# A change to a kernel

A Trainium2 kernel in raw Bass. Each change is traced through the code before it is run; then its result is given, and at the end why.

## The inputs

From the reference program:

~~~python
D_MODEL = 1024
BATCH = 1
SEQ = 256
DEPTH = 2
HEAD_DIM = 64
N_HEADS = 4
MIX_WIDTH = N_HEADS * HEAD_DIM
N_BRANCH = 4
NORM_EPS = 1e-6
MASK_VALUE = -1e30
SB_QBLOCK = 128
RWKV_DECAY_LORA = 64
RWKV_AAA_LORA = 64
RWKV_MV_LORA = 32
RWKV_GATE_LORA = 128
RWKV_GN_EPS = 64e-5
MOBA_BLOCK = 256
MOBA_TOPK = 3
MOBA_QCHUNK = 32
ROPE_THETA = 500000.0
ROPE_DIM = HEAD_DIM // 4
HGRN_CHUNK = 16
D_FF = -(-(8 * D_MODEL) // (3 * 256)) * 256
SB_COLS = 3 * MIX_WIDTH
RWKV_COLS = 3 * MIX_WIDTH + RWKV_DECAY_LORA + RWKV_AAA_LORA + RWKV_GATE_LORA
MOBA_COLS = 3 * MIX_WIDTH
HGRN_COLS = 4 * MIX_WIDTH
SB_OFF = 0
RWKV_OFF = SB_OFF + SB_COLS
MOBA_OFF = RWKV_OFF + RWKV_COLS
HGRN_OFF = MOBA_OFF + MOBA_COLS
GATE_OFF = HGRN_OFF + HGRN_COLS
IN_COLS = GATE_OFF + N_BRANCH * D_MODEL
DEPTH_2 = 1
GRID_W = 64
CTX_LEN = 256
MLA_HEADS = 8
QK_NOPE = 128
QK_ROPE = 64
V_DIM = 128
Q_LORA = 384
KV_LORA = 256
ROPE_BASE = 10000.0
ROPE_PAIRS = QK_ROPE // 4
Q_BLOCK = 128
ML_HEADS = 4
def setup_inputs(seed=0):
    out = dict(first_inputs(seed))
    for name, value in second_inputs(seed + 1).items():
        if name != "x":
            out[name + "_2"] = value
    return out
def setup_inputs(seed=0):
    import zlib
    import numpy as np
    out = dict(_drawn_inputs(seed))
    spreads = {}
    factors = {'rwkv_k_k': 5.491,
     'rwkv_gn_w': 5.96,
     'rwkv_gn_b': 6.034,
     'rwkv_v0': 5.82,
     'hgrn_gn_g': 6.109,
     'final_g': 2.674,
     'ctx_2': 3.308,
     'b_mod_2': 3.99,
     'norm1_2': 8.0,
     'q_norm_2': 8.0,
     'w_uq_2': 3.894,
     'kv_norm_2': 8.0,
     'conv_b_2': 8.0,
     'ml_norm_2': 8.0,
     'ml_skip_2': 8.0,
     'norm2_2': 8.0,
     'final_norm_2': 2.803}
    for name, (base, spread) in spreads.items():
        noise = np.random.default_rng([zlib.crc32(name.encode()), seed]).standard_normal(out[name].shape)
        drawn = base * np.exp(spread * noise) if base else spread * noise
        out[name] = jnp.asarray(drawn.astype(out[name].dtype))
    for name, factor in factors.items():
        out[name] = (out[name] * factor).astype(out[name].dtype)
    return out
~~~

## The kernel

This version passes the check below. Parts that the changes do not touch are left out, as marked.

~~~python
from contextlib import ExitStack
import numpy as np
import concourse.bass as bass
from concourse import mybir
ALU = mybir.AluOpType
ACT = mybir.ActivationFunctionType
F32 = mybir.dt.float32
I32 = mybir.dt.int32
U32 = mybir.dt.uint32
AX = mybir.AxisListType.X
L = 2
DFF = 2816
KI = 8
NEG = -1.0e30
EPS = 1e-6
GN_EPS = 64e-5
EM05 = float(np.exp(-0.5))
IN1 = 7680
IN2 = 4800
SLOT = 4096
NSLOT = 3
def constants():
# ... lines 23 to 25 left out
    parts = {}
# ... lines 27 to 73 left out
    col = np.tile(np.arange(64, dtype=np.float32), 4)
# ... lines 75 to 105 left out
        arrays.append(np.ascontiguousarray(np.concatenate([parts[k] for k in names], 1)))
    return arrays, off
CST_GROUPS = [["ident", "ones", "misc", "ge", "rmask"],
# ... lines 109 to 115 left out
def col_offsets():
    off, n = {}, 0
    for l in range(L):
        for k, w in COLS1:
            off[(k, l)] = n
            n += w
    for k, w in COLS2:
        off[k] = n
        n += w
    return off, n
class Queue:
    def __init__(self, name, sem, chained):
        self.name, self.sem, self.chained = name, sem, chained
        self.items, self.count, self.seen = [], 0, {}
        self.t = None
    def wait(self, *tokens):
        for tok in tokens:
            if tok is None:
                continue
            sem, val = tok
            if self.seen.get(id(sem), 0) >= val:
                continue
            self.seen[id(sem)] = val
            self.items.append(("wait", sem, val))
    def op(self, fn, *deps, sem=None, inc=1, signal=True):
        self.wait(*deps)
        if self.chained:
            self.wait(self.t)
        if not signal:
            self.items.append(("op", fn, None, 0))
            return None
        if sem is None:
            self.count += 1
            self.items.append(("op", fn, self.sem, 1))
            self.t = (self.sem, self.count)
            return self.t
        self.items.append(("op", fn, sem, inc))
        return None
    def play(self, eng):
        for it in self.items:
            if it[0] == "wait":
                eng.wait_ge(it[1], it[2])
            else:
                ins = it[1](eng)
                if it[2] is not None:
                    ins.then_inc(it[2], it[3])
class Bank:
    def __init__(self, tile):
        self.tile, self.free = tile, None
class Slot:
    def __init__(self, tile, sem):
        self.tile, self.sem, self.n, self.free = tile, sem, 0, None
def build(nc, a, outs, coff, ooff, ocols):
    with ExitStack() as ctx:
        sem = lambda n: ctx.enter_context(nc.semaphore(n))
        PE = Queue("pe", sem("s_pe"), False)
        V = Queue("v", sem("s_v"), True)
        A = Queue("a", sem("s_a"), True)
        G = Queue("g", sem("s_g"), True)
        SP = Queue("sp", sem("s_sp"), False)
        engines = [PE, V, A, G]
        cst0 = ctx.enter_context(nc.sbuf_tensor("cst0", list(a["cst0"].shape), F32))
        col = ctx.enter_context(nc.sbuf_tensor("col", [128, ocols], F32))
        ring = ctx.enter_context(nc.sbuf_tensor("ring", [128, NSLOT, SLOT], F32))
        ARENA = 43248
        LOW = 15456
        RLEN = ARENA - LOW
        low = ctx.enter_context(nc.sbuf_tensor("low", [128, LOW], F32))
        with nc.sbuf_tensor("high", [128, RLEN], F32) as high:
            pass
        rarena = ctx.enter_context(nc.sbuf_tensor("rarena", [128, RLEN], mybir.dt.float32r))
        banks = [Bank(ctx.enter_context(nc.psum_tensor(f"ps{i}", [128, 512], F32))) for i in range(8)]
# ... lines 188 to 190 left out
        place = {"top": 0}
        def alloc(*shape):
            n = int(np.prod(shape))
            o = place["top"]
            if o < LOW < o + n:
                o = LOW
            place["top"] = o + n
            place["max"] = max(place.get("max", 0), place["top"])
            assert place["top"] <= ARENA, (place["top"], ARENA)
            ap = low[:, o:o + n] if o < LOW else high[:, o - LOW:o - LOW + n]
            if len(shape) == 2:
                ap = ap.rearrange("p (a b) -> p a b", a=shape[0])
            if len(shape) == 3:
                ap = ap.rearrange("p (a b c) -> p a b c", a=shape[0], b=shape[1])
            if len(shape) == 4:
                ap = ap.rearrange("p (a b c d) -> p a b c d", a=shape[0], b=shape[1], c=shape[2])
            return ap
        rplace = {"top": 0}
        def ralloc(*shape):
            n = int(np.prod(shape))
            o = rplace["top"]
            rplace["top"] += n
            assert o + n <= RLEN and place["top"] <= LOW, (o + n, place["top"])
            ap = rarena[:, o:o + n].bitcast(F32)
            if len(shape) == 2:
                ap = ap.rearrange("p (a b) -> p a b", a=shape[0])
            return ap
        def barrier():
            now = [e.t for e in engines]
            for e in engines:
                e.wait(*now)
        def free_to(mark):
            barrier()
            place["top"] = mark
            rplace["top"] = 0
        turn = {"m": 0, "p": 0}
        MB, PB = [0, 1, 2, 3, 4], [5, 6, 7]
        def bank(kind="m"):
            which = MB if kind == "m" else PB
            b = banks[which[turn[kind] % len(which)]]
            turn[kind] += 1
            return b
        def load(srcs, n=None):
            s = slots.pop(0)
            slots.append(s)
            for dst, src in srcs(s.tile):
                SP.op(lambda e, d=dst, r=src: e.dma_start(d, r), s.free, sem=s.sem, inc=16)
                s.n += 16
            s.ready = (s.sem, s.n)
            return s
        def mms(lst, *deps):
            PE.wait(*deps)
            for i, (o, l, r, st, sp) in enumerate(lst):
                last = i == len(lst) - 1
                PE.op(lambda e, o=o, l=l, r=r, st=st, sp=sp: e.matmul(o, l, r, start=st, stop=sp),
                      signal=last)
            return PE.t
        def tps(lst, *deps):
            PE.wait(*deps)
            for i, (o, x) in enumerate(lst):
                k = x.shape[0]
                PE.op(lambda e, o=o, x=x, k=k: e.transpose(o, x, c("ident")[0:k, 0:k]), signal=(i == len(lst) - 1))
            return PE.t
        def group(out, pairs):
            n = len(pairs)
            return [(out, l, r, i == 0, i == n - 1) for i, (l, r) in enumerate(pairs)]
        def tt(q, out, x, y, op, *deps):
            return q.op(lambda e: e.tensor_tensor(out, x, y, op), *deps)
        def ts(q, out, x, s1, s2, op0, op1, *deps):
            if s2 is None:
                return q.op(lambda e: e.tensor_scalar(out, x, s1, None, op0), *deps)
            return q.op(lambda e: e.tensor_scalar(out, x, s1, s2, op0, op1), *deps)
        def stt(out, x, s, y, op0, op1, *deps):
            return V.op(lambda e: e.scalar_tensor_tensor(out=out, in0=x, scalar=s, in1=y, op0=op0, op1=op1), *deps)
        def cp(q, out, x, *deps):
            if q is A:
                return q.op(lambda e: e.activation(out, x, ACT.Copy), *deps)
            return q.op(lambda e: e.tensor_copy(out, x), *deps)
        def act(out, x, f, *deps, scale=1.0, bias=None, accum=None):
            def go(e):
                kw = {}
                if bias is not None:
                    kw["bias"] = bias
                if accum is not None:
                    kw["accum_out"] = accum
                return e.activation(out, x, f, scale=scale, **kw)
            return A.op(go, *deps)
        def sigmoid(out, x, *deps, bias=None, scale=1.0):
            tok = act(out, x, ACT.Exp, *deps, scale=-scale, bias=bias)
            ts(V, out, out, 1.0, None, ALU.add, None, tok)
            V.op(lambda e: e.reciprocal(out, out))
            return tok
        def half_tanh(out, x, *deps, bias=None):
            return act(out, x, ACT.Tanh, *deps, scale=0.5, bias=bias)
        def memset(q, out, v, *deps):
            return q.op(lambda e: e.memset(out, v), *deps)
        def c(name, i=None, w=128):
            g, o, n = coff[name]
            if i is None:
                return cst[g][:, o:o + n]
            return cst[g][:, o + i * w:o + (i + 1) * w]
        def pc(key, i=0, n=1):
            return col[:, ooff[key] + i:ooff[key] + i + n]
        misc = lambda i: c("misc")[:, i:i + 1]
        npar = {"n": 0}
        def par(dst, src):
            A.items.append(("op", lambda e: e.dma_start(dst, src), s_par, 16))
            npar["n"] += 16
        x = alloc(8, 256)
        mod = alloc(48, 2)
        cc = alloc(8, 2)
        cst = [cst0, None, None]
# ... lines 303 to 306 left out
        bg = alloc(16)
        top_2 = place["top"]
        cst[1] = alloc(a["cst1"].shape[1])
        par(cst[1], a["cst1"])
# ... lines 311 to 334 left out
        mrow = alloc(512)
        top_p = place["top"]
        x_tok = alloc(2, 1024)
        par(x_tok, a["x"].rearrange("b (t p) d -> p (b t) d", p=128))
        par_tok = (s_par, npar["n"])
        for e in engines:
            e.wait(par_tok)
        memset(V, lb[:, 0, :], 0.0)
        tt(V, dl, pc(("hgrn_lb_logits", 1), 0, 2), pc(("hgrn_lb_logits", 0), 0, 2), ALU.subtract)
        act(lb[:, 1, :], dl, ACT.Sigmoid, V.t)
        ts(V, oml, lb, -1.0, 1.0, ALU.mult, ALU.add, A.t)
        ts(V, noml, oml, -1.0, None, ALU.mult, None)
        ts(V, hv0, pc("rwkv_v0", 0, 2), 0.5, None, ALU.mult, None)
        for l in range(L):
            ts(V, ha0[:, l, :], pc(("rwkv_a0", l), 0, 2), 0.5, None, ALU.mult, None)
            ts(V, hgn[:, l, :], pc(("hgrn_gn_g", l), 0, 2), 0.5, None, ALU.mult, None)
            ts(V, oka[:, l, :], pc(("rwkv_k_a", l), 0, 2), -1.0, 1.0, ALU.mult, ALU.add)
        memset(V, mrow, 0.0)
        for z, k_ in enumerate(("c_2", "c_ctx_2")):
            sigmoid(cc[:, :, z], pc(k_, 0, 8))
            tt(V, cc[:, :, z], cc[:, :, z], pc(k_, 0, 8), ALU.mult)
        for t in range(2):
            for h in range(2):
                b = bank()
                bt = b.tile[:, :].rearrange("p (a n) -> p a n", a=4)
                tps([(bt[:, i, :], x_tok[:, t, (4 * h + i) * 128:(4 * h + i + 1) * 128]) for i in range(4)], b.free)
                b.free = cp(A, x[:, 4 * h:4 * h + 4, 128 * t:128 * t + 128], bt, PE.t)
        free_to(top_p)
        fr = lambda ap: ap.bitcast(mybir.dt.float32r)
        def split(hi, lo, src, *deps):
            cp(A, fr(hi), src, *deps)
            return tt(V, fr(lo), src, hi, ALU.subtract, A.t, *deps)
        def split_new(src, n, N):
            hi, lo = ralloc(n, N), ralloc(n, N)
            for i in range(0, n, 2):
                w_ = min(2, n - i)
                split(hi[:, i:i + w_, :], lo[:, i:i + w_, :], src[:, i:i + w_, :], V.t)
            return hi, lo
        def mms3(out, lst, start, stop, *deps):
            n = len(lst)
            return mms([(out, fr(l), fr(r), start and i == 0 and j == 0, stop and i == n - 1 and j == 2)
                        for i, (wh, wl, xh, xl) in enumerate(lst)
                        for j, (l, r) in enumerate(((wh, xh), (wh, xl), (wl, xh)))], *deps)
        class Split:
            def __init__(self, n):
                self.buf = [ralloc(2, 2048) for _ in range(n)]
                self.free = [None] * n
                self.n = n
            def run(self, jobs):
                for _ in self.steps(jobs):
                    pass
            def steps(self, jobs):
                ready = {}
                for m in range(len(jobs) + 2):
                    if m < len(jobs):
                        slot, off, w_, _ = jobs[m]
                        s, bf = slot(), self.buf[m % self.n]
                        ready[m] = s.free = split(bf[:, 0, 0:w_], bf[:, 1, 0:w_], s.tile[:, off:off + w_], s.ready,
                                                  self.free[m % self.n])
                    if m >= 2:
                        j = m - 2
                        w_, bf = jobs[j][2], self.buf[j % self.n]
                        jobs[j][3](bf[:, 0, 0:w_], bf[:, 1, 0:w_], ready[j])
                        self.free[j % self.n] = PE.t
                    yield
        def norm(dst, src, n, N, gcol, D, eps, *deps, g2=None, shift=None, sq=None):
            sq = alloc(n, N) if sq is None else sq
            rs = alloc(N)
            act(sq, src, ACT.Square, *deps)
            b = bank()
            mms(group(b.tile[:, 0:N], [(c("ones"), sq[:, i, :]) for i in range(n)]), A.t, b.free)
            act(rs, b.tile[:, 0:N], ACT.Ln, PE.t, scale=1.0 / D, bias=misc(eps))
            b.free = A.t
            act(rs, rs, ACT.Exp, scale=-0.5)
            for i in range(n):
                stt(dst[:, i, :], src[:, i, :], gcol[:, i:i + 1], rs, ALU.mult, ALU.mult, A.t)
                if shift is not None:
                    ts(V, dst[:, i, :], dst[:, i, :], g2[:, i:i + 1], shift[:, i:i + 1], ALU.mult, ALU.add)
            return V.t
        def wtile(name, view, c0, w):
            K = view.shape[0]
            k = K // 128
            s = load(lambda t: [(t[:, 0:k * w].rearrange("p (k n) -> p k n", k=k),
                                 view[:, c0:c0 + w].rearrange("(k p) n -> p k n", p=128))])
            return s, s.tile[:, 0:k * w].rearrange("p (k n) -> p k n", k=k)
        def proj_c(s, w, hT, widths, c0, N, sink, *deps, kind="p", last=True):
            k = w.shape[1]
            o = c0
            for i, m in enumerate(widths):
                b = bank(kind)
                mms(group(b.tile[0:m, 0:N], [(w[:, j, o:o + m], hT[:, j, 0:N]) for j in range(k)]),
                    s.ready, b.free, *deps)
                s.free = PE.t
                b.free = sink(i, b.tile[0:m, 0:N], PE.t)
                o += m
        def proj_t(s, w, hT, t, c0, n, sink, *deps, kind="p"):
            k = w.shape[1]
            b = bank(kind)
            mms(group(b.tile[:, 0:n], [(hT[:, j, 128 * t:128 * t + 128], w[:, j, c0:c0 + n]) for j in range(k)]),
                s.ready, b.free, *deps)
            s.free = PE.t
            b.free = sink(b.tile[:, 0:n], PE.t)
        def run(mixers, fill, rate):
            due = 0.0
            while mixers or fill:
                for gx in list(mixers) or [None]:
                    if gx is not None and next(gx, "end") == "end":
                        mixers.remove(gx)
                    due += rate
                    while due >= 1 and fill:
                        due -= 1
                        if next(fill[0], "end") == "end":
                            fill.pop(0)
        def mod_gen():
            cc_t = V.t
            for g3 in range(3):
                b = bank("p")
                PE.wait(b.free)
                for kq in range(4):
                    s = load(lambda t: [(t.rearrange("p (k n) -> p k n", k=2),
                                         a["w_mod_2"][0][256 * kq:256 * kq + 256, 2048 * g3:2048 * g3 + 2048]
                                         .rearrange("(k p) n -> p k n", p=128))])
# ... lines 457 to 467 left out
                for j in range(4):
                    m0 = 4 * (4 * g3 + j)
                    b.free = tt(V, mod[:, m0:m0 + 4, :], tv[:, :, j, :],
                                pc("b_mod_2", m0, 4).unsqueeze(2).to_broadcast([128, 4, 2]), ALU.add, PE.t)
                yield
        def layer(l):
            top = place["top"]
            h = alloc(8, 256)
            gates = alloc(8, 256)
            ys = [alloc(2, 256) for _ in range(3)]
            norm(h, x, 8, 256, pc(("norm1_g", l), 0, 8), 1024, 1, sq=gates)
            hready = V.t
            W = a["w_in"][l]
# ... lines 481 to 488 left out
            hf = alloc(2, 256)
            hi = alloc(2, 256)
            hg = alloc(2, 256)
            mark = place["top"]
            rp = alloc(8, 257)
            memset(V, rp[:, :, 0:1], 0.0)
            evr = lambda o: (lambda i, p, t: cp(A if i % 2 else V, rp[:, o + i, 1:257], p, t))
            for ch in range(2):
                s, w = wtile("w_in", W, 768 + 512 * ch, 512)
                proj_c(s, w, h, [128] * 4, 0, 256, evr(4 * ch), hready)
            rp_t = (V.t, A.t)
            def units(c0, w, parts):
                s, wt = wtile("w_in", W, c0, w)
                late = None
                o = 0
                for kind, n, sink in parts:
                    b = bank("p")
                    if kind == "c":
# ... lines 507 to 519 left out
                    s.free = mms(lst[4:8])
                    def late(b=b, out=out, sink=sink, t=PE.t):
                        b.free = sink(out, t)
                    yield
                late()
            def gate_gen(n, buf):
                for ch in range(2):
                    yield from units(3584 + 1024 * n + 512 * ch, 512, [
                        ("c", 128, lambda p, t, i=i: half_tanh(buf[:, 4 * ch + i, :], p, t)) for i in range(4)])
# ... lines 529 to 541 left out
            def branch_tile(n):
                return load(lambda t: [(t[:, 0:2048].rearrange("p (k n) -> p k n", k=2),
                                        a["w_branch"][l, n].rearrange("(k p) n -> p k n", p=128))])
# ... lines 545 to 588 left out
            def moba_gen():
                P = alloc(4, 384)
                rq = P.rearrange("p a b -> p (a b)")[:, 0:1024].rearrange("p (a n) -> p a n", a=4)
                PT = alloc(4, 384)
# ... lines 593 to 601 left out
                for hd in range(4):
# ... lines 603 to 633 left out
                    yield
            def group_norm(y, dst, eps, mean, tmp):
                yv = y.rearrange("p a b -> p (a b)").rearrange("p (g d) -> p g d", d=64)
                tv = tmp.rearrange("p a b -> p (a b)").rearrange("p (g d) -> p g d", d=64)
# ... lines 638 to 648 left out
            def hgrn_gen():
# ... lines 650 to 652 left out
                E = alloc(2, 2, 256)
                ST = alloc(8, 128)
# ... lines 655 to 744 left out
            def rwkv_gen():
# ... lines 746 to 844 left out
                AR = alloc(2, 2, 2, 128)
                KB = alloc(2, 2, 256)
# ... lines 847 to 890 left out
                D = rflat[:, 0:1024].rearrange("p (a n) -> p a n", a=8)
                DT = rflat[:, 1024:2048].rearrange("p (a n) -> p a n", a=8)
                X = ene.rearrange("p a b -> p (a b)").rearrange("p (a n) -> p a n", a=8)
                LT = lambda n: M4[:, n, 0:128]
# ... lines 895 to 924 left out
                S = alloc(2, 2, 64)
                Wt = alloc(256)
                U = alloc(256)
                y = alloc(2, 256)
                byq = lambda z: z.rearrange("p (i q d) -> p i q d", q=2, d=64)
                for t in range(2):
                    for q in range(2):
                        b = bank()
                        lst = []
                        for i in range(2):
                            hd, po, n = 2 * i + q, 64 * q, 4 * t + 2 * i + q
                            prs = [(M4[:, n, 256:384], Vt[:, t, 64 * hd:64 * hd + 64])]
                            if t:
                                prs.append((AR[po:po + 64, i, t, 0, :], S[po:po + 64, 1, i, :]))
                            lst += group(b.tile[:, 64 * i:64 * i + 64], prs)
                        mms(lst, V.t, kb_t, b.free)
# ... lines 941 to 947 left out
                    for q in range(2):
                        b = bank()
                        lst = []
                        for i in range(2):
# ... lines 952 to 954 left out
                            if t:
                                prs.append((AR[po:po + 64, i, t, 1, :], S[po:po + 64, 1, i, :]))
                            lst += group(b.tile[:, 64 * i:64 * i + 64], prs)
                        mms(lst, V.t, b.free)
# ... lines 959 to 980 left out
                for i in range(2):
                    ts(V, ys[1][:, i, :], bt[:, i, :], pc(("rwkv_gn_w", l), i), pc(("rwkv_gn_b", l), i), ALU.mult,
                       ALU.add, PE.t)
                b.free = V.t
# ... lines 985 to 987 left out
            def silu_sink(i, p, t):
                tok = half_tanh(hg[:, i, :], p, t)
                return stt(hg[:, i, :], hg[:, i, :], 1.0, p, ALU.add, ALU.mult, tok)
            def proj_gen():
                ev = lambda q, dst, sc=1.0: (lambda p, t: act(dst, p, ACT.Copy, t, scale=sc) if q is A
                                             else cp(V, dst, p, t))
                yield from units(2560, 512, [("c", 0, ev(A, hq[:, i, :])) for i in range(2)] +
                                 [("c", 0, lambda p, t, i=i: sigmoid(hf[:, i, :], p, t)) for i in range(2)])
                yield from units(3072, 512, [(t, 256, ev(A, hi[:, t, :])) for t in range(2)] +
                                 [("c", 0, lambda p, t, i=i: silu_sink(i, p, t)) for i in range(2)])
                yield from units(0, 512, [("c", 0, ev(A, sqk[:, i, :], 0.125 if i < 2 else 1.0)) for i in range(4)])
                yield from units(512, 256, [(t, 256, ev(A, sv[:, t, :])) for t in range(2)])
                yield from units(1792, 512, [("c", 0, ev(A, mqk[:, i, :], 0.125 if i < 2 else 1.0)) for i in range(4)])
                yield from units(2304, 256, [(t, 256, ev(A, mv[:, t, :])) for t in range(2)])
            run([rwkv_gen()], [proj_gen(), gate_gen(1, mg), gate_gen(0, gates)] + ([mod_gen()] if l == 0 else []),
                1.6 if l == 0 else 1.4)
            s = branch_tile(1)
            branch(1, None, True, s, s.tile[:, 0:2048].rearrange("p (k n) -> p k n", k=2), 0)
            free_to(mark)
            gx2 = [gates] + [alloc(8, 256) for _ in range(2)]
            hh_t = sqk_t = sv_t = m_t = None
            run([hgrn_gen(), sb_gen(), moba_gen()], [gate_gen(n, g_) for n, g_ in zip((2, 3), gx2[1:])], 0.9)
            for n, g_ in zip((0, 2, 3), gx2):
                s = branch_tile(n)
                branch(n, g_, False, s, s.tile[:, 0:2048].rearrange("p (k n) -> p k n", k=2), 0)
            mg_t = V.t
            for half in range(2):
                s, w = wtile("w_out", a["w_out"][l], 512 * half, 512)
                proj_c(s, w, mg, [128] * 4, 0, 256,
                       lambda i, p, t, half=half: stt(x[:, 4 * half + i, :], p, 0.5, x[:, 4 * half + i, :], ALU.mult,
                                                      ALU.add, t),
                       mg_t)
            free_to(top)
            h = alloc(8, 256)
            wb = Split(3)
            norm(h, x, 8, 256, pc(("norm2_g", l), 0, 8), 1024, 1,
                 sq=h)
            hh, hl = split_new(h, 8, 256)
            ach, acl = ralloc(22, 256), ralloc(22, 256)
            tmp = alloc(2, 2, 256)
            used = [None, None]
            jobs = []
            for ch in range(11):
                held = {}
                def slot(ch=ch, held=held):
                    if not held:
                        held["s"] = load(lambda t: [
                            (t.rearrange("p (z k n) -> p z k n", z=2, k=8)[:, z],
                             a[nm][l][:, 256 * ch:256 * ch + 256].rearrange("(k p) n -> p k n", p=128))
                            for z, nm in enumerate(("w_ffn_gate", "w_ffn_up"))])
                    return held["s"]
                def use(z, wh, wl, rd, ch=ch, held=held):
                    wh, wl = (q.rearrange("p (k n) -> p k n", k=8) for q in (wh, wl))
                    if z == 0:
                        held["b"] = [bank(), bank()]
                    for i in range(2):
                        b = held["b"][i]
                        t = mms3(b.tile[:, 256 * z:256 * z + 256],
                                 [(wh[:, j, 128 * i:128 * i + 128], wl[:, j, 128 * i:128 * i + 128], hh[:, j, :],
                                   hl[:, j, :]) for j in range(8)], True, True, rd, b.free)
                        n = 2 * ch + i
                        if z == 0:
                            b.free = held[i] = act(tmp[:, 0, i, :], b.tile[:, 0:256], ACT.Silu, t, used[i])
                        else:
                            tv = tmp[:, 1, i, :]
                            b.free = tt(V, tv, tmp[:, 0, i, :], b.tile[:, 256:512], ALU.mult, t, held[i])
                            used[i] = b.free
                            cp(A, fr(ach[:, n, :]), tv, V.t)
                            tt(V, fr(acl[:, n, :]), tv, ach[:, n, :], ALU.subtract, A.t)
                for z in range(2):
                    jobs.append((slot, 2048 * z, 2048, lambda wh, wl, rd, z=z, use=use: use(z, wh, wl, rd)))
            for half in range(2):
                for kc in range(3):
                    nk = 8 if kc < 2 else 6
                    held = {}
                    def slot(kc=kc, nk=nk, half=half, held=held):
                        if not held:
                            held["s"] = load(lambda t: [(
                                t[:, 0:nk * 512].rearrange("p (k n) -> p k n", k=nk),
                                a["w_ffn_down"][l][1024 * kc:1024 * kc + 128 * nk, 512 * half:512 * half + 512]
                                .rearrange("(k p) n -> p k n", p=128))])
                        return held["s"]
                    for k0 in range(0, nk, 4):
                        kn_ = min(4, nk - k0)
                        def use(wh, wl, rd, k0=8 * kc + k0, kn_=kn_, half=half):
                            wh, wl = (q.rearrange("p (k n) -> p k n", k=kn_) for q in (wh, wl))
                            bs = [banks[i] for i in ((0, 1, 2, 3), (4, 5, 6, 7))[half]]
                            dep = (V.t, A.t) if k0 == 0 else ()
                            for m in range(4):
                                t = mms3(bs[m].tile[:, 0:256],
                                         [(wh[:, j, 128 * m:128 * m + 128], wl[:, j, 128 * m:128 * m + 128],
                                           ach[:, k0 + j, :], acl[:, k0 + j, :]) for j in range(kn_)],
                                         k0 == 0, k0 + kn_ == 22, rd, bs[m].free if k0 == 0 else None, *dep)
                                i = 4 * half + m
                                if k0 + kn_ == 22:
                                    bs[m].free = tt(V, x[:, i, :], x[:, i, :], bs[m].tile[:, 0:256], ALU.add, t)
                        jobs.append((slot, 512 * k0, 512 * kn_, use))
            wb.run(jobs)
            free_to(top)
        for l in range(L):
            layer(l)
        xn = alloc(8, 256)
        norm(xn, x, 8, 256, pc("final_g", 0, 8), 1024, 1, V.t)
        cp(V, x, xn)
        free_to(top_2)
        cst[2] = alloc(a["cst2"].shape[1])
        npar["n"] += 16
        A.op(lambda e: e.dma_start(cst[2], a["cst2"]), sem=s_par, inc=16)
        for e in engines:
            e.wait((s_par, npar["n"]))
        sc1 = alloc(8, 2)
        sc2 = alloc(8)
        ts(V, sc1, mod[:, 8:16, :], 1.0, None, ALU.add, None)
        ts(V, sc2, mod[:, 32:40, 0], 1.0, None, ALU.add, None)
        mark_h = place["top"]
        ymla = alloc(8, 256)
        xm = alloc(8, 2, 260)
        sgz = alloc(8, 256)
        ql = alloc(3, 256)
        kvl = alloc(2, 512)
        kpe = alloc(512)
        qn = alloc(3, 256)
        xc = alloc(8, 512)
        mark_a = mark_l = place["top"]
        hc = alloc(8, 512)
        gtm = alloc(2, 256)
        mark_c = place["top"]
        ctxT = alloc(8, 256)
        ct = alloc(2, 1024)
        A.op(lambda e: e.dma_start(ct, a["ctx_2"].rearrange("b (t p) d -> p (b t) d", p=128)), sem=s_par, inc=16)
        npar["n"] += 16
        ct_tok = (s_par, npar["n"])
        for t in range(2):
            for h in range(2):
                b = bank()
                bt = b.tile[:, :].rearrange("p (a n) -> p a n", a=4)
                tps([(bt[:, i, :], ct[:, t, (4 * h + i) * 128:(4 * h + i + 1) * 128]) for i in range(4)], b.free, ct_tok)
                b.free = cp(A, ctxT[:, 4 * h:4 * h + 4, 128 * t:128 * t + 128], bt, PE.t)
        norm(hc[:, :, 0:256], ctxT, 8, 256, pc("norm1_2", 0, 8), 1024, 1, V.t, g2=sc1[:, :, 1], shift=mod[:, 0:8, 1])
        norm(hc[:, :, 256:512], x, 8, 256, pc("norm1_2", 0, 8), 1024, 1, V.t, g2=sc1[:, :, 0], shift=mod[:, 0:8, 0])
        free_to(mark_c)
        lat = hc[:, :, 256:512]
        hc_t = V.t
        W2 = a["w_in_2"][0]
        memset(V, xm[:, :, :, 0:2], 0.0)
        memset(V, xm[:, :, :, 258:260], 0.0)
        s, w = wtile("w_in_2", W2, 0, 384)
        proj_c(s, w, lat, [128] * 3, 0, 256, lambda i, p, t: cp(A, ql[:, i, :], p, t), hc_t)
        s, w = wtile("w_in_2", W2, 384, 320)
        proj_c(s, w, hc, [128, 128, 64], 0, 512,
               lambda i, p, t: cp(A, kvl[:, i, :] if i < 2 else kpe[0:64, :], p, t))
        for half in range(2):
            s, w = wtile("w_in_2", W2, 704 + 512 * half, 512)
            proj_c(s, w, hc, [128] * 4, 0, 512, lambda i, p, t, half=half: cp(
                V, xm[:, 4 * half + i, :, 2:258], p.rearrange("p (a n) -> p a n", a=2), t))
        for half in range(2):
            s, w = wtile("w_in_2", W2, 1728 + 512 * half, 512)
            proj_c(s, w, lat, [128] * 4, 0, 256, lambda i, p, t, half=half: act(sgz[:, 4 * half + i, :], p, ACT.Sigmoid, t))
        for half in range(2):
            s, w = wtile("w_in_2", W2, 2752 + 512 * half, 512)
            proj_c(s, w, lat, [128] * 4, 0, 256, lambda i, p, t, half=half: act(ymla[:, 4 * half + i, :], p, ACT.Sigmoid, t))
        gused = [None, None]
        for half in range(2):
            s, w = wtile("w_in_2", W2, 3776 + 512 * half, 512)
            def gsink(i, p, t, half=half):
                tok = act(gtm[:, i % 2, :], p, ACT.Sigmoid, t, gused[i % 2])
                gused[i % 2] = tt(V, sgz[:, 4 * half + i, :], sgz[:, 4 * half + i, :], gtm[:, i % 2, :], ALU.mult, tok)
                return tok
            proj_c(s, w, lat, [128] * 4, 0, 256, gsink)
        free_to(mark_l)
        kvn = alloc(2, 512)
        qnope = alloc(8, 256)
        qpe = alloc(8, 256)
        qr = alloc(8, 256)
        norm(qn, ql, 3, 256, pc("q_norm_2", 0, 3), 384, 1, sq=qr[:, 0:3, :])
        norm(kvn, kvl, 2, 512, pc("kv_norm_2", 0, 2), 256, 1,
             sq=qr[:, 4:8, :].rearrange("p a b -> p (a b)").rearrange("p (a b) -> p a b", a=2))
        nt = V.t
        kn = alloc(8, 512)
        vm = alloc(4, 1024)
        for ch in range(2):
            s, w = wtile("w_uq", a["w_uq_2"][0], 768 * ch, 768)
            for hh in range(4):
                hd = 4 * ch + hh
                proj_c(s, w, qn, [128, 64], 192 * hh, 256,
                       lambda i, p, t, hd=hd: cp(A, qnope[:, hd, :] if i == 0 else qpe[0:64, hd, :], p, t), nt)
        qpe_t = A.t
        for ch in range(2):
            s, w = wtile("w_ukv", a["w_ukv_2"][0], 1024 * ch, 1024)
            for hh in range(4):
                hd = 4 * ch + hh
                proj_c(s, w, kvn, [128], 256 * hh, 512, lambda i, p, t, hd=hd: cp(A, kn[:, hd, :], p, t), nt)
            for st in range(4):
                b = bank("p")
# ... lines 1182 to 1197 left out
        b = bank()
        mms([(b.tile[0:64, 0:256], c("arot")[0:64, 0:64], kpe[0:64, 256:512], True, True)], qpe_t, b.free)
        kr = alloc(256)
        b.free = tt(V, kr[0:64, :], b.tile[0:64, 0:256], c("asin")[0:64, :], ALU.mult, PE.t)
        tt(V, kpe[0:64, 256:512], kpe[0:64, 256:512], c("acos")[0:64, :], ALU.mult)
        tt(V, kpe[0:64, 256:512], kpe[0:64, 256:512], kr[0:64, :], ALU.add)
        pe_t = (V.t, A.t)
        SCL = float((128 + 64) ** -0.5)
        def mla_gen(first, step, own):
            P = alloc(2, 512)
            PT = alloc(4, 256)
            st = alloc(2, 3)
            pt_used = None
            for hd in range(first, 8, step):
                for t in range(2):
                    b = own[t]
                    mms(group(b.tile[:, :], [(qnope[:, hd, 128 * t:128 * t + 128], kn[:, hd, :]),
                                             (qpe[0:64, hd, 128 * t:128 * t + 128], kpe[0:64, :])]), b.free, *pe_t)
                    b.made = PE.t
                yield
# ... lines 1218 to 1240 left out
                yield
                b.free = tt(V, ymla[:, hd, :], ymla[:, hd, :], b.tile[:, 0:256], ALU.mult, pt_used)
        def conv_gen():
            for i in range(8):
                src = lambda o: xm[:, i, :, o:o + 256]
                d = xc[:, i, :].rearrange("p (a n) -> p a n", a=2)
                ts(V, d, src(0), pc("conv_w_2", i), pc("conv_b_2", i), ALU.mult, ALU.add)
                for o in range(1, 5):
                    stt(d, src(o), pc("conv_w_2", 8 * o + i), d, ALU.mult, ALU.add)
                    if o % 2:
                        yield
        run([mla_gen(q, 3, banks[2 * q:2 * q + 2]) for q in range(3)] + [conv_gen()], [], 0)
        free_to(mark_a)
        qT = alloc(8, 512)
        kT = alloc(8, 512)
        v1 = alloc(4, 4, 257)
        for i in range(0, 8, 4):
            xc_t = act(xc[:, i:i + 4, :], xc[:, i:i + 4, :], ACT.Silu)
        mark_b = place["top"]
        BD = alloc(3, 8, 128)
        vT = alloc(8, 512)
        bd_t = {}
        for z, nm in ((2, "w_vblk_2"), (0, "w_qblk_2"), (1, "w_kblk_2")):
            for i in range(8):
                bd_t[z, i] = tt(V, BD[:, z, i, :].rearrange("p (n k) -> p n k", k=4),
                                pc(nm, 4 * i, 4).unsqueeze(1).to_broadcast([128, 32, 4]),
                                c("bd").rearrange("p (n k) -> p n k", k=4), ALU.mult)
        for z, dst in ((2, vT), (0, qT), (1, kT)):
            for i in range(8):
                b = bank()
                rhs = xc[:, i, :] if z < 2 else xm[:, i, :, 2:258]
                o = b.tile[:, :] if z < 2 else b.tile[:, :].rearrange("p (a n) -> p a n", a=2)
                mms([(o, BD[:, z, i, :], rhs, True, True)], bd_t[z, i], None if z == 2 else xc_t, b.free)
# ... lines 1274 to 1290 left out
        b.free = cp(V, gt, b.tile[:, 0:64].rearrange("p (t n) -> p t n", t=4), PE.t)
# ... lines 1292 to 1296 left out
        XT = alloc(2, 8, 4)
# ... lines 1298 to 1308 left out
        for d in range(2):
            bi, bf = bank(), bank()
            order = [0, 1, 2, 3] if d == 0 else [1, 0, 3, 2]
            R = c("ident") if d == 0 else c("flip")
# ... lines 1313 to 1334 left out
        b.free = cp(V, g_nat, b.tile[:, 0:32].rearrange("p (a n) -> p a n", n=4), PE.t)
        def stat(d, kind, nat):
            if d == 0:
                return XT[:, 0, {"g": 0, "M": 4, "cum": 6}[kind] + nat, :]
            if kind == "g":
                return g_nat[:, [1, 0, 3, 2][nat], :]
            return g_nat[:, {"M": 4, "cum": 6}[kind] + 1 - nat, :]
# ... lines 1342 to 1344 left out
        act(em_, em_, ACT.Exp, V.t, scale=-1.0)
# ... lines 1346 to 1348 left out
        SC = alloc(2, 4, 256)
        sc_made, sc_used = [None, None], [None, None]
        def head_gen(d, par_):
            bcol = alloc(2, 128)
            Mb = alloc(256)
            AE = alloc(4, 256)
# ... lines 1355 to 1402 left out
        run([head_gen(d, par_) for par_ in range(2) for d in range(2)], [], 0)
# ... lines 1404 to 1409 left out
        act(ss, ss, ACT.Ln, V.t, scale=1.0 / 256, bias=misc(1))
# ... lines 1411 to 1428 left out
        for half in range(2):
            s, w = wtile("w_out", a["w_out_2"][0], 512 * half, 512)
            def sink(i, p, t, half=half):
                i = 4 * half + i
                return stt(x[:, i, :], p, mod[:, 16 + i, 0:1], x[:, i, :], ALU.mult, ALU.add, t)
# ... lines 1434 to 1448 left out
        rs = alloc(2, 3)
# ... lines 1450 to 1453 left out
        b.free = cp(V, lgt, b.tile[:, 0:32].rearrange("p (a n) -> p a n", a=2), PE.t)
# ... lines 1455 to 1464 left out
        b.free = cp(V, at[0:16, 0, :], b.tile[0:16, 0:256], PE.t)
# ... lines 1466 to 1477 left out
        for z, src in enumerate((ixf, mx)):
# ... lines 1479 to 1481 left out
        SG = alloc(2, 512)
# ... lines 1483 to 1488 left out
        bx.free = by.free = V.t
        SGT = alloc(4, 256)
# ... lines 1491 to 1505 left out
        for g_ in range(4):
            def stream(nm, lhs, bs, deps):
                for b in bs:
                    PE.wait(b.free)
                for k in range(8):
                    s = load(lambda t: [(t.rearrange("p (e n) -> p e n", e=4),
                                         a[nm][0, 4 * g_:4 * g_ + 4, 128 * k:128 * k + 128, :].rearrange("e p n -> p e n"))])
                    w = s.tile.rearrange("p (e n) -> p e n", e=4)
                    s.free = mms([(bs[ch].tile[32 * e_:32 * e_ + 32, :], lhs(k, e_), w[:, e_, 512 * ch:512 * ch + 512],
                                   k == 0, k == 7) for ch in range(2) for e_ in range(4)], s.ready, *deps)
                return PE.t
# ... lines 1517 to 1545 left out
        SP.op(lambda e: e.dma_start(outs.rearrange("b (t p) d -> p (b t) d", p=128), ot), A.t, sem=s_out, inc=16)
        SP.wait((s_out, 16))
        block = ctx.enter_context(nc.Block())
        @block.sync
        def _(e):
            SP.play(e)
        @block.gpsimd
        def _(e):
            G.play(e)
        @block.scalar
        def _(e):
            A.play(e)
        @block.vector
        def _(e):
            V.play(e)
        @block.tensor
        def _(e):
            PE.play(e)
_NAMES = ["x", "w_in", "rwkv_w0", "rwkv_w2", "rwkv_a2", "rwkv_g2", "rwkv_v1", "rwkv_v2", "w_branch", "w_out",
# ... lines 1565 to 1568 left out
    def put(v, n):
        out.append(np.asarray(v).reshape(n, 128).T)
# ... lines 1571 to 1580 left out
def kernel(**inputs):
# ... lines 1582 to 1594 left out
    for name, v in given.items():
        arrays[f"in_{name}_dram"] = v
        a[name] = nc.dram_tensor(f"in_{name}_dram", v.shape, _mybir.dt.from_np(v.dtype), kind="ExternalInput").ap()
    out = nc.dram_tensor("out_0_dram", (1, 256, 1024), _mybir.dt.float32, kind="ExternalOutput").ap()
# ... lines 1599 to 1602 left out
~~~

## The check

Each version is built for the chip and then run in the instruction-level simulator with its race detector on. The run must end, and the outputs must be finite and agree with the reference within bounds. A version can fail by a data race, a semaphore race, a deadlock, NaN or inf, wrong values, a read of memory that it has not written, or a refusal by the build. The simulator fills memory that was never written with NaN and refuses most reads of bytes that still belong to an earlier tile.

## Change 1, to the kernel above

~~~diff
--- before.py
+++ after.py
@@ -364,12 +364,9 @@
         def split(hi, lo, src, *deps):
             cp(A, fr(hi), src, *deps)
             return tt(V, fr(lo), src, hi, ALU.subtract, A.t, *deps)
-        def split_new(src, n, N):
-            hi, lo = ralloc(n, N), ralloc(n, N)
+        def split_all(hi, lo, src, n):
             for i in range(0, n, 2):
-                w_ = min(2, n - i)
-                split(hi[:, i:i + w_, :], lo[:, i:i + w_, :], src[:, i:i + w_, :], V.t)
-            return hi, lo
+                split(hi[:, i:i + 2, :], lo[:, i:i + 2, :], src[:, i:i + 2, :], V.t)
         def mms3(out, lst, start, stop, *deps):
             n = len(lst)
             return mms([(out, fr(l), fr(r), start and i == 0 and j == 0, stop and i == n - 1 and j == 2)
@@ -380,9 +377,6 @@
                 self.buf = [ralloc(2, 2048) for _ in range(n)]
                 self.free = [None] * n
                 self.n = n
-            def run(self, jobs):
-                for _ in self.steps(jobs):
-                    pass
             def steps(self, jobs):
                 ready = {}
                 for m in range(len(jobs) + 2):
@@ -397,9 +391,9 @@
                         jobs[j][3](bf[:, 0, 0:w_], bf[:, 1, 0:w_], ready[j])
                         self.free[j % self.n] = PE.t
                     yield
-        def norm(dst, src, n, N, gcol, D, eps, *deps, g2=None, shift=None, sq=None):
+        def norm(dst, src, n, N, gcol, D, eps, *deps, g2=None, shift=None, sq=None, rs=None):
             sq = alloc(n, N) if sq is None else sq
-            rs = alloc(N)
+            rs = alloc(N) if rs is None else rs
             act(sq, src, ACT.Square, *deps)
             b = bank()
             mms(group(b.tile[:, 0:N], [(c("ones"), sq[:, i, :]) for i in range(n)]), A.t, b.free)
@@ -1020,9 +1014,7 @@
             free_to(top)
             h = alloc(8, 256)
             wb = Split(3)
-            norm(h, x, 8, 256, pc(("norm2_g", l), 0, 8), 1024, 1,
-                 sq=h)
-            hh, hl = split_new(h, 8, 256)
+            hh, hl = ralloc(8, 256), ralloc(8, 256)
             ach, acl = ralloc(22, 256), ralloc(22, 256)
             tmp = alloc(2, 2, 256)
             used = [None, None]
@@ -1082,7 +1074,13 @@
                                 if k0 + kn_ == 22:
                                     bs[m].free = tt(V, x[:, i, :], x[:, i, :], bs[m].tile[:, 0:256], ALU.add, t)
                         jobs.append((slot, 512 * k0, 512 * kn_, use))
-            wb.run(jobs)
+            steps = wb.steps(jobs)
+            next(steps)
+            next(steps)
+            norm(h, x, 8, 256, pc(("norm2_g", l), 0, 8), 1024, 1, sq=h)
+            split_all(hh, hl, h, 8)
+            for _ in steps:
+                pass
             free_to(top)
         for l in range(L):
             layer(l)
@@ -1107,54 +1105,73 @@
         kvl = alloc(2, 512)
         kpe = alloc(512)
         qn = alloc(3, 256)
-        xc = alloc(8, 512)
-        mark_a = mark_l = place["top"]
-        hc = alloc(8, 512)
-        gtm = alloc(2, 256)
-        mark_c = place["top"]
-        ctxT = alloc(8, 256)
-        ct = alloc(2, 1024)
+        gtm = qn
+        rs_ = ql[:, 0, :]
+        flat = xm.rearrange("p a b c -> p (a b c)")
+        ct = flat[:, 0:2048].rearrange("p (a b) -> p a b", a=2)
+        ctxT = flat[:, 2048:4096].rearrange("p (a b) -> p a b", a=8)
         A.op(lambda e: e.dma_start(ct, a["ctx_2"].rearrange("b (t p) d -> p (b t) d", p=128)), sem=s_par, inc=16)
         npar["n"] += 16
         ct_tok = (s_par, npar["n"])
+        wb = Split(3)
+        hh, hl = ralloc(8, 512), ralloc(8, 512)
+        jobs = []
+        def columns(c0, w, N, sink):
+            for s0 in range(0, w, 512):
+                parts = [(o, min(256, w - o)) for o in range(s0, min(w, s0 + 512), 256)]
+                held = {}
+                def slot(held=held, parts=parts):
+                    if not held:
+                        held["s"] = load(lambda t: [
+                            (t[:, 2048 * z:2048 * z + 8 * n].rearrange("p (k n) -> p k n", k=8),
+                             a["w_in_2"][0][:, c0 + o:c0 + o + n].rearrange("(k p) n -> p k n", p=128))
+                            for z, (o, n) in enumerate(parts)])
+                    return held["s"]
+                for z, (o, n) in enumerate(parts):
+                    def use(wh, wl, rd, o=o, n=n):
+                        wh, wl = (q.rearrange("p (k n) -> p k n", k=8) for q in (wh, wl))
+                        for c_ in range(0, n, 128):
+                            m = min(128, n - c_)
+                            b = bank()
+                            t = mms3(b.tile[0:m, 0:N], [(wh[:, j, c_:c_ + m], wl[:, j, c_:c_ + m],
+                                                         hh[:, j, 512 - N:512], hl[:, j, 512 - N:512])
+                                                        for j in range(8)], True, True, rd, b.free)
+                            b.free = sink((o + c_) // 128, b.tile[0:m, 0:N], t)
+                    jobs.append((slot, 2048 * z, 8 * n, use))
+        columns(0, 384, 256, lambda i, p, t: cp(A, ql[:, i, :], p, t))
+        columns(384, 320, 512, lambda i, p, t: cp(A, kvl[:, i, :] if i < 2 else kpe[0:64, :], p, t))
+        columns(704, 1024, 512, lambda i, p, t: cp(V, xm[:, i, :, 2:258], p.rearrange("p (a n) -> p a n", a=2), t))
+        columns(1728, 1024, 256, lambda i, p, t: act(sgz[:, i, :], p, ACT.Sigmoid, t))
+        columns(2752, 1024, 256, lambda i, p, t: act(ymla[:, i, :], p, ACT.Sigmoid, t))
+        gused = [None, None]
+        def gsink(i, p, t):
+            tok = act(gtm[:, i % 2, :], p, ACT.Sigmoid, t, gused[i % 2])
+            gused[i % 2] = tt(V, sgz[:, i, :], sgz[:, i, :], gtm[:, i % 2, :], ALU.mult, tok)
+            return tok
+        columns(3776, 1024, 256, gsink)
+        steps = wb.steps(jobs)
+        next(steps)
+        next(steps)
+        norm(sgz, x, 8, 256, pc("norm1_2", 0, 8), 1024, 1, V.t, g2=sc1[:, :, 0], shift=mod[:, 0:8, 0], sq=sgz,
+             rs=rs_)
+        split_all(hh[:, :, 256:512], hl[:, :, 256:512], sgz, 8)
         for t in range(2):
             for h in range(2):
                 b = bank()
                 bt = b.tile[:, :].rearrange("p (a n) -> p a n", a=4)
                 tps([(bt[:, i, :], ct[:, t, (4 * h + i) * 128:(4 * h + i + 1) * 128]) for i in range(4)], b.free, ct_tok)
                 b.free = cp(A, ctxT[:, 4 * h:4 * h + 4, 128 * t:128 * t + 128], bt, PE.t)
-        norm(hc[:, :, 0:256], ctxT, 8, 256, pc("norm1_2", 0, 8), 1024, 1, V.t, g2=sc1[:, :, 1], shift=mod[:, 0:8, 1])
-        norm(hc[:, :, 256:512], x, 8, 256, pc("norm1_2", 0, 8), 1024, 1, V.t, g2=sc1[:, :, 0], shift=mod[:, 0:8, 0])
-        free_to(mark_c)
-        lat = hc[:, :, 256:512]
-        hc_t = V.t
-        W2 = a["w_in_2"][0]
+        norm(ymla, ctxT, 8, 256, pc("norm1_2", 0, 8), 1024, 1, V.t, g2=sc1[:, :, 1], shift=mod[:, 0:8, 1], sq=ymla,
+             rs=rs_)
+        split_all(hh[:, :, 0:256], hl[:, :, 0:256], ymla, 8)
+        barrier()
         memset(V, xm[:, :, :, 0:2], 0.0)
         memset(V, xm[:, :, :, 258:260], 0.0)
-        s, w = wtile("w_in_2", W2, 0, 384)
-        proj_c(s, w, lat, [128] * 3, 0, 256, lambda i, p, t: cp(A, ql[:, i, :], p, t), hc_t)
-        s, w = wtile("w_in_2", W2, 384, 320)
-        proj_c(s, w, hc, [128, 128, 64], 0, 512,
-               lambda i, p, t: cp(A, kvl[:, i, :] if i < 2 else kpe[0:64, :], p, t))
-        for half in range(2):
-            s, w = wtile("w_in_2", W2, 704 + 512 * half, 512)
-            proj_c(s, w, hc, [128] * 4, 0, 512, lambda i, p, t, half=half: cp(
-                V, xm[:, 4 * half + i, :, 2:258], p.rearrange("p (a n) -> p a n", a=2), t))
-        for half in range(2):
-            s, w = wtile("w_in_2", W2, 1728 + 512 * half, 512)
-            proj_c(s, w, lat, [128] * 4, 0, 256, lambda i, p, t, half=half: act(sgz[:, 4 * half + i, :], p, ACT.Sigmoid, t))
-        for half in range(2):
-            s, w = wtile("w_in_2", W2, 2752 + 512 * half, 512)
-            proj_c(s, w, lat, [128] * 4, 0, 256, lambda i, p, t, half=half: act(ymla[:, 4 * half + i, :], p, ACT.Sigmoid, t))
-        gused = [None, None]
-        for half in range(2):
-            s, w = wtile("w_in_2", W2, 3776 + 512 * half, 512)
-            def gsink(i, p, t, half=half):
-                tok = act(gtm[:, i % 2, :], p, ACT.Sigmoid, t, gused[i % 2])
-                gused[i % 2] = tt(V, sgz[:, 4 * half + i, :], sgz[:, 4 * half + i, :], gtm[:, i % 2, :], ALU.mult, tok)
-                return tok
-            proj_c(s, w, lat, [128] * 4, 0, 256, gsink)
-        free_to(mark_l)
+        for _ in steps:
+            pass
+        free_to(place["top"])
+        xc = alloc(8, 512)
+        mark_a = place["top"]
         kvn = alloc(2, 512)
         qnope = alloc(8, 256)
         qpe = alloc(8, 256)
~~~

### Trace

1. Hunks in order.
   - Hunk 1: `split_new` becomes `split_all(hi, lo, src, n)`, which allocates nothing.
   - Hunk 2: `Split.run` is removed.
   - Hunk 3: `norm` takes an optional `rs`.
   - Hunk 4 (FFN): `hh, hl` are allocated by `ralloc` without being filled; the norm and split leave this place.
   - Hunk 5 (FFN): `wb.run(jobs)` becomes two `next(steps)`, then norm, `split_all`, then the remaining steps.
   - Hunk 6 (second part): `xc`, `gtm`, `ctxT`, `ct` are re-placed. `ct`/`ctxT` alias `xm`, `gtm` aliases `qn`, `rs_` aliases `ql`. `w_in_2` goes through `Split(3)` and `mms3`, on "m" banks instead of "p" banks.

2. Hunks 1 to 3. The loop runs i = 0, 2, 4, 6 for n = 8, which matches the `w_ = 2` slices of before. `rs=None` falls back to `alloc(N)`. No remaining printed caller of `wb.run` or `split_new` is left.

3. Space in the FFN. `rarena`: 3·4096 + 2·2048 + 2·5632 = 12288 + 4096 + 11264 = 27648 columns, against RLEN = 43248 − 15456 = 27792, a margin of 144 columns (576 bytes). This is the same sum as before. In `low`, the order was h 2048, rs 256, tmp 1024; it is now h, tmp, rs, and both add to 3328 columns. `high` aliases `rarena` from column 0, so a `tmp` past LOW would have overwritten `wb.buf[0]`; the old sum therefore fitted below LOW, and the new one fits too.

4. Do the two early `next(steps)` calls use a matrix product? m = 0 and m = 1 enter `if m < len(jobs)` but not `if m >= 2`. Each only loads and splits. Jobs 0 and 1 share one ring slot through `held` (ch = 0, z = 0 and 1). Their `cp(A, ...)` waits on `s.ready`, and the `tt` on V waits on A.t. The buffers `wb.buf[0]` and `wb.buf[1]` lie over old `high` bytes, and `free_to(top)` has put a barrier on all four engines. No fault lies in these two steps themselves.

5. Who orders `hh`/`hl` before the first reader in the FFN?
   - Let V's count be K after the split of job 0: `ready[0] = (s_v, K)`. The split of job 1 gives `ready[1] = (s_v, K+1)`.
   - The norm then adds eight `stt` on V: K+2 to K+9.
   - `split_all` adds four V writes of `hl`, K+10 to K+13, each after an A copy into `hh`.
   - At m = 2, job 2 is split (V reaches K+14), and then `jobs[0][3](..., ready[0])` is called.

6. Job 0's products are `mms3(..., True, True, rd, b.free)` with operands `hh[:, j, :]` and `hl[:, j, :]`. The waits put on PE are `rd = (s_v, K)` and `b.free` of the chosen bank. Does `b.free` reach further?
   - `held["b"] = [bank(), bank()]` takes the two MB banks after the norm's bank in the rotation of five. Their `free` tokens were set in the mixer or output phase, before the splits.
   - Even the norm's bank has only the Ln's token, `b.free = A.t`, which precedes the Exp, the `stt` and the copies into `hh`.
   - Neither covers K+10 to K+13 or the A copies.

7. Could an earlier wait on PE close it? The last PE work before job 0 is the norm's group over `c("ones")`, which waited on A's Square. `PE = Queue("pe", ..., False)` is not chained, and no `barrier()` stands between `split_all(hh, hl, h, 8)` and `for _ in steps`. So PE may start job 0 right after its norm matmuls, while A is still at Ln and Exp and V has not yet begun the `stt`. The Trainium skill's architecture page says that engines run independent streams and synchronise only through semaphores, so program text order closes nothing here.

8. The old order against the new one. Previously `split_new` came before `wb.run`, so `ready[0]` was a V token issued after all of `hl`; V is chained and each `tt` waited on A.t, so that token covered `hh` too. With the new order only job 2 onward has that property: `ready[2] = (s_v, K+14)`. Jobs 0 and 1 (ch = 0, gate and up, both output tiles) read `hh`/`hl` with no ordering against their writers. Job 1's later waits are `ready[1] = K+1` and `b.free = held[i]`, the Silu on A. That Silu is queued on chained A after job 2's copy, so job 1 is pulled behind A's copies into `hh`; A itself does not wait for the last V write of `hl` except through the `tmp` dependencies. Job 0 has no such help.

9. What does job 0 see? `hh` occupies `rarena` columns 12288 to 14335, bytes that the mixers may have used through `high`. The contents would be stale or unwritten, and the read overlaps unordered writes from A and V. The exposure recurs in both layers.

10. Second part, same pattern. After the second `split_all(hh[:, :, 0:256], ...)` there is a `barrier()` before `for _ in steps`. PE then waits on the last V and A tokens, so the early `ready[0]` does no harm. That line closes the same question here.

11. Aliases in the second part.
   - `ct` is 0:2048 and `ctxT` 2048:4096 of xm's 4160 columns; the first xm writers, the memsets, follow the barrier.
   - `rs_` is rewritten in the second norm after that norm's Square waited on the V.t of the first `split_all`.
   - `sq=sgz` with `dst=sgz`: each `stt` waits on the Exp, which follows the PE reads.
   - `gtm` on `qn` is finished before `norm(qn, ...)` by `free_to(place["top"])`.

12. Space in the second part. `rarena` is 12288 + 8192 = 20480 ≤ 27792. In `low`, the printed allocations add to about 13528 columns, which leaves 1928 for `cst2` and the allocations in lines 303 to 306. Those sizes are left out, so no verdict rests on them. `xc` moves after the last `ralloc` use, behind `free_to`.

13. Forecast. The unordered read in the FFN exists on every schedule: PE job 0 in layer 0 reads `hh`/`hl` with a wait that predates their writes. NaN or stale bytes would be a consequence of that missing order. A detected data race is expected first; a report as an unwritten read or as NaN is the lesser possibility.

Verdict before the run: it fails with a data race (chance of passing: 4 in 100).

### Result

The version read memory that it had not written, or went out of bounds.

~~~text
RuntimeError: Attempt to read data for sbuf tensor rarena (id: 11) accessed memory that's potentially conflicting with
  - high (line 184, 
~~~

## Trying a fix

Steps 5 to 9 found this fault. The message, cut after "line 184", names `rarena` as read and `high` as conflicting: the `hh`/`hl` columns of step 9, reached by job 0. PE needs the last `split_all` token; the second part already has `barrier()`.

~~~diff
--- before.py
+++ after.py
@@ -1080,4 +1080,5 @@
             norm(h, x, 8, 256, pc(("norm2_g", l), 0, 8), 1024, 1, sq=h)
             split_all(hh, hl, h, 8)
+            PE.wait(V.t)
             for _ in steps:
                 pass
~~~

The last `hl` write is on chained V and waits on the last copy into `hh`, so one V token orders PE's products after all eight writes, in both layers. That token's producers need only the norm's matmuls, queued earlier on PE, so no cycle arises, and no space is added. The remaining risk is a fault in the rewritten second part, such as its aliases over `xm`, which this run never reached; their barriers look sufficient. Chance of passing: 89 in 100.

The patched version passed the check.

The run confirms that `PE.wait(V.t)` closes the fault: the patched version passes, rewritten second part included, though it was not run on a chip. It cures the fault and keeps the two primed splits. No other printed place needs the wait. The cause credits step 9 with the "`hh`/`hl` columns"; that step places only `hh`, and `hl` follows at 14336 to 16383.

## Why change 1 failed

A consumer is ordered after another engine's writes only through the tokens that its own engine has waited on by then. A token saved before a shared operand is filled says nothing about that operand, however late the consumer stands in the program text. Before the change, `split_new` came before `wb.run(jobs)`, so `ready[0]` already covered both halves.

A chip would be harmed too (not run): the Trainium skill says engines synchronise only through semaphores, so PE would multiply stale bytes.

The trace in hindsight. Steps 5 to 8 reached the cause; step 13 ranked the report wrongly: "A detected data race is expected first". It assumed the race detector speaks before the memory check, without working out which access happens first.

The printed code settles that. V is chained, so K precedes every `stt`, and the `stt` also need Ln, which waits on the norm's `PE.t`. PE is therefore released before any copy into `hh`, and the stated check "refuses most reads of bytes that still belong to an earlier tile". Step 9 had the stale bytes in hand, but wrote "may have used" and did not follow the read to that refusal.

Step 8's "with no ordering against their writers" is too strong for job 1, as its own later sentence on the Silu partly says. Job 1's `b.free = held[i]` is a Silu on chained A, behind all copies into `hh`. The last of those copies waited on K+12, so only the final `hl` write, K+13, is left unordered. Step 10's closure of the second part stands, as the patched version's pass bears out, and the sums in steps 3 and 12 recount correctly.

To carry over. When work is primed ahead of the code that fills a shared operand, check that the primed jobs' saved tokens, or another wait that the reading engine makes before them, cover that operand's writers. If the reader is released before the first write and the bytes last belonged to another tensor, expect this simulator to refuse the read.
